# A change to a kernel

A Trainium2 kernel in raw Bass. Each change is traced through the code before it is run; then its result is given, and at the end why.

## The inputs

From the reference program:

~~~python
D_MODEL = 1024
BATCH = 1
SEQ = 512
DEPTH = 4
N_MIXERS = 3
N_HEADS = 16
HEAD_DIM = 64
Q_DIM = N_HEADS * HEAD_DIM
N_KV_HEADS = 4
GQA_GROUP = N_HEADS // N_KV_HEADS
WINDOW = 128
BLOCK = 128
GMLP_WIDTH = D_MODEL
GMLP_CHUNK = 128
GMLP_GROUPS = 8
GMLP_GROUP_DIM = GMLP_WIDTH // GMLP_GROUPS
KV_RANK = 128
IDX_HEADS = 8
IDX_DIM = 64
TOPK_MAX = 256
REL_BUCKETS = 32
REL_MAX_DIST = 128
D_FF = 2816
CONV_WIDTH = 3
EPS = 1e-6
SWA_IN = (N_HEADS + 2 * N_KV_HEADS) * HEAD_DIM
DSA_SPLITS = (Q_DIM, Q_DIM + KV_RANK, Q_DIM + KV_RANK + IDX_HEADS * IDX_DIM, Q_DIM + KV_RANK + IDX_HEADS * IDX_DIM + IDX_DIM)
DSA_IN = DSA_SPLITS[3] + IDX_HEADS
kernel_name = 'hybrid_swa_gmlp_dsa_convffn'
~~~

The reference program's inputs, by name, type and shape:

~~~text
x: float32 [1, 512, 1024]
rel_bias: float32 [32, 16]
l0_norm_pre_mix: float32 [1024]
l0_norm_post_mix: float32 [1024]
l0_attn_w_in: float32 [1024, 1536]
l0_attn_sinks: float32 [16]
l0_attn_w_out: float32 [1024, 1024]
l0_norm_pre_ffn: float32 [1024]
l0_norm_post_ffn: float32 [1024]
l0_ffn_w_up: float32 [1024, 5632]
l0_ffn_conv_w: float32 [3, 5632]
l0_ffn_conv_b: float32 [5632]
l0_ffn_w_down: float32 [2816, 1024]
l1_norm_pre_mix: float32 [1024]
l1_norm_post_mix: float32 [1024]
l1_gmlp_w_in: float32 [1024, 2048]
l1_gmlp_ln_g: float32 [1024]
l1_gmlp_ln_b: float32 [1024]
l1_gmlp_w_s: float32 [8, 128, 128]
l1_gmlp_b_s: float32 [8, 128]
l1_gmlp_w_out: float32 [1024, 1024]
l1_norm_pre_ffn: float32 [1024]
l1_norm_post_ffn: float32 [1024]
l1_ffn_w_up: float32 [1024, 5632]
l1_ffn_conv_w: float32 [3, 5632]
l1_ffn_conv_b: float32 [5632]
l1_ffn_w_down: float32 [2816, 1024]
l2_norm_pre_mix: float32 [1024]
l2_norm_post_mix: float32 [1024]
l2_dsa_w_in: float32 [1024, 1736]
l2_dsa_kv_norm: float32 [128]
l2_dsa_kidx_norm: float32 [64]
l2_dsa_w_uk: float32 [128, 16, 64]
l2_dsa_w_uv: float32 [128, 16, 64]
l2_dsa_w_out: float32 [1024, 1024]
l2_norm_pre_ffn: float32 [1024]
l2_norm_post_ffn: float32 [1024]
l2_ffn_w_up: float32 [1024, 5632]
l2_ffn_conv_w: float32 [3, 5632]
l2_ffn_conv_b: float32 [5632]
l2_ffn_w_down: float32 [2816, 1024]
l3_norm_pre_mix: float32 [1024]
l3_norm_post_mix: float32 [1024]
l3_attn_w_in: float32 [1024, 1536]
l3_attn_sinks: float32 [16]
l3_attn_w_out: float32 [1024, 1024]
l3_norm_pre_ffn: float32 [1024]
l3_norm_post_ffn: float32 [1024]
l3_ffn_w_up: float32 [1024, 5632]
l3_ffn_conv_w: float32 [3, 5632]
l3_ffn_conv_b: float32 [5632]
l3_ffn_w_down: float32 [2816, 1024]
~~~

## The kernel

This version passes the check below. Parts that the changes do not touch are left out, as marked.

~~~python
import math
from contextlib import ExitStack
import numpy as np
import concourse.bass as bass
from concourse import mybir
P = 128
D = 1024
SEQ = 512
DEPTH = 4
KT = D // P
TT = SEQ // P
HEADS = 16
HD = 64
KV_HEADS = 4
PAIRS = HEADS // 2
FF = 2816
FFT = FF // P
GROUPS = 8
IDX_HEADS = 8
TOPK = 128
BUCKETS = 32
MAX_DIST = 128
EPS = 1e-6
RING = 4
RAW = 2
AHEAD = RING
KINDS = [i % 3 for i in range(DEPTH)]
IN_SLABS = {0: 12, 1: 16, 2: 16}
OUT_SLABS = D // P
UP_SLABS = 2 * FFT
LAYER_SLABS = [IN_SLABS[k] + OUT_SLABS + UP_SLABS + FFT for k in KINDS]
BASE = [sum(LAYER_SLABS[:i]) for i in range(DEPTH)]
SLABS = sum(LAYER_SLABS)
UNITS = PAIRS * TT
ATT = {0: 0, 2: 1, 3: 2}
MASKED = -1.0e30
FUTURE = -1.0e38
TAKEN = -3.0e38
REV = 384
def bucket_rows():
    dist = np.maximum(255 - np.arange(REV), 0)
    exact = BUCKETS // 2
    df = np.maximum(dist, 1).astype(np.float32)
    large = exact + (np.log(df / np.float32(exact)) / np.float32(math.log(MAX_DIST / exact))
                     * np.float32(BUCKETS - exact)).astype(np.int32)
    bucket = np.where(dist < exact, dist, np.minimum(large, BUCKETS - 1))
    return (np.arange(BUCKETS)[:, None] == bucket[None, :]).astype(np.float32)
def build(nc, slabs, x_in, gains, conv, sinks, rel_bias, onehot, wsT, ln_g, ln_b, b_s, kv_g, kidx_g, out):
    f32, f32r, bf16 = mybir.dt.float32, mybir.dt.float32r, mybir.dt.bfloat16
    ALU = mybir.AluOpType
    ACT = mybir.ActivationFunctionType
    AX = mybir.AxisListType
    bias_dram = nc.dram_tensor("bias_dram", [P, HEADS, 2 * P], f32, kind="Internal").ap()
    bias_rows = nc.dram_tensor("bias_rows", [HEADS, REV], f32, kind="Internal").ap()
    with ExitStack() as ctx:
        def sb(name, shape, dt=f32):
            return ctx.enter_context(nc.sbuf_tensor(name, shape, dt))
        def sem(name):
            return ctx.enter_context(nc.semaphore(name))
# ... lines 60 to 62 left out
        x = sb("x", [P, TT, D])
        h_hi = sb("h_hi", [P, KT, SEQ], f32r)
        h_lo = sb("h_lo", [P, KT, SEQ], f32r)
        act = sb("act", [P, 24, SEQ])
        a_hi = sb("a_hi", [P, 2, SEQ], f32r)
        a_lo = sb("a_lo", [P, 2, SEQ], f32r)
        vbuf = sb("vbuf", [P, TT, D])
        work = sb("work", [P, 4, D])
        bias = sb("bias", [P, HEADS, 2 * P])
        g_post = sb("g_post", [P, D])
# ... lines 73 to 75 left out
        halves = sb("halves", [P, 2, P])
        mask = sb("mask", [P, TT - 1, SEQ], bf16)
        ident = sb("ident", [P, P])
        ident16 = sb("ident16", [P, P], bf16)
        sink_sb = sb("sink_sb", [P, 2, HEADS])
        nsink = sb("nsink", [P, 2, HEADS])
        kv_gain = sb("kv_gain", [P, P])
        kidx_gain = sb("kidx_gain", [P, HD])
        rb_sb = sb("rb_sb", [BUCKETS, HEADS])
        ss = sb("ss", [P, 16])
# ... lines 86 to 100 left out
        ps = ctx.enter_context(nc.psum_tensor("ps", [P, 8, SEQ], f32))
# ... lines 102 to 130 left out
        xn_made = sem("xn_made")
        xn_T = sem("xn_T")
        h_hi_made = sem("h_hi_made")
        h_made = sem("h_made")
        tap2 = sem("tap2")
        tap1 = sem("tap1")
        tap0 = sem("tap0")
        silu_done = sem("silu_done")
        gated = sem("gated")
        a_hi_made = sem("a_hi_made")
        a_made = sem("a_made")
        kv_ready = sem("kv_ready")
        q_ev = sem("q_ev")
        q_staged = sem("q_staged")
        s_done = sem("s_done")
        s_added = sem("s_added")
        s_max = sem("s_max")
        negm_made = sem("negm_made")
        sm_ready = sem("sm_ready")
        p_made = sem("p_made")
        pT_done = sem("pT_done")
        pT_ev0 = sem("pT_ev0")
        pT_ev1 = sem("pT_ev1")
        dsum_made = sem("dsum_made")
        rden_made = sem("rden_made")
        o_done = sem("o_done")
        o_ev = sem("o_ev")
        oT_done = sem("oT_done")
        oT_ev = sem("oT_ev")
        v_ev = sem("v_ev")
        bn1 = sem("bn1")
        bn2 = sem("bn2")
        bn_ms = sem("bn_ms")
        bn_rt = sem("bn_rt")
        bn_r = sem("bn_r")
        ln1 = sem("ln1")
        ln2 = sem("ln2")
        ln_done = sem("ln_done")
        ws_masked = sem("ws_masked")
        u_ev = sem("u_ev")
        mix_done = sem("mix_done")
        mix_b = sem("mix_b")
        mix_u = sem("mix_u")
        ix_ss = sem("ix_ss")
# ... lines 175 to 192 left out
        K_AT, Q_AT, QI_AT, SC_AT, KI_AT = 8, 16, 0, 4, 7
        WS = act[:, 8:10, :].rearrange("p a (g t) -> p (a g) t", t=P)
        LNG = act[:, 10:12, :]
        LNB = act[:, 12:14, :]
        BS = act[:, 14:16, :].rearrange("p a (g t) -> p (a g) t", t=P)
        U_AT = 16
        EXTRA = 5
        def two(ap):
            return ap.rearrange("p (a b) -> p a b", a=2)
        def toks(t):
            return slice(t * P, (t + 1) * P)
        def lagged(i, j, lag):
            j -= lag
            if j < 0:
                if isinstance(i, int) and i == 0:
                    return None
                return i - 1, j + 2 * TT
            return i, j
        def unit_no(a, i, j):
            return 2 * TT * i + (UNITS * a + j)
        def keys(kind, b):
            return list(range(b + 1)) if kind == 2 else [t for t in (b - 1, b) if t >= 0]
        BODIES = PAIRS // 2
        block = ctx.enter_context(nc.Block())
        @block.sync
        def _(sp):
            for r in range(RAW):
                sp.dma_start(raw[:, r, :], slabs[r]).then_inc(raw_in[r], 16)
            with sp.Fori(1, SLABS // RAW) as i:
                for r in range(RAW):
                    sp.wait_ge(lo_made, RAW * i + (r - RAW + 1))
                    sp.dma_start(raw[:, r, :], slabs[RAW * i + r]).then_inc(raw_in[r], 16)
            sp.wait_ge(out_done, 16 * TT)
        @block.gpsimd
        def _(pool):
            pool.memset(ident[:, :], 0.0).then_inc(consts_made, 1)
            pool.memset(ident16[:, :], 0.0).then_inc(consts_made, 1)
            pool.wait_ge(consts_made, 2)
            for m in (ident, ident16):
                pool.affine_select(out=m[:, :], in_=m[:, :], compare_op=ALU.not_equal, fill=1.0, base=0,
                                   pattern=[[-1, P]], channel_multiplier=1).then_inc(consts_made, 1)
            def mask_bias(a, kind):
                pool.wait_ge(bias_in, 16 * (a + 1))
                cur = bias[:, :, P:2 * P]
                pool.affine_select(out=cur, in_=cur, compare_op=ALU.is_ge, fill=MASKED, base=0,
                                   pattern=[[0, HEADS], [-1, P]], channel_multiplier=1).then_inc(bias_ready, 1)
                prev = bias[:, :, 0:P]
                if kind == 0:
                    pool.wait_ge(bias_ready, BIAS_READY[a] - 1)
                    pool.affine_select(out=prev, in_=prev, compare_op=ALU.is_gt, fill=MASKED, base=0,
                                       pattern=[[0, HEADS], [1, P]], channel_multiplier=-1).then_inc(bias_ready, 1)
            def stage_queries(a):
                pool.wait_ge(halves_made, 1)
                pool.wait_ge(q_ev, PAIRS * (a + 1))
                def body(i, first):
                    for j in range(2 * TT):
                        b = j % TT
                        if not (first and j < TT):
                            pool.wait_ge(s_done, unit_no(a, i, j) - TT + 1)
                        pool.wait_ge(halves_made, 1)
                        pool.tensor_tensor(q_stage[:, b, :, :],
                                           act[:, 2 * i + (Q_AT + j // TT), toks(b)].unsqueeze(1).to_broadcast([P, 2, P]),
                                           halves[:, :, :], ALU.mult).then_inc(q_staged, 1)
# ... lines 256 to 274 left out
        def _(sc):
            def split_hi(c, i=0):
                if isinstance(i, int) and c + 4 * i >= SLABS:
                    return
                sc.wait_ge(raw_in[c % RAW], 32 * i + 16 * (c // RAW + 1))
                if not (isinstance(i, int) and c + 4 * i < RING):
                    sc.wait_ge(w_used, 4 * i + (c - RING + 1))
                sc.activation(w_hi[:, c % RING, :], raw[:, c % RAW, :], ACT.Copy).then_inc(hi_made, 1)
            def load_gains(k):
                if k > 0:
                    sc.wait_ge(xn_made, TT * k)
                    sc.dma_start(g_post[:, :], gains[2 * k - 1].partition_broadcast(P)).then_inc(gains_in, 16)
                if k < 2 * DEPTH:
                    sc.dma_start(g_pre[:, :], gains[2 * k].partition_broadcast(P)).then_inc(gains_in, 16)
            def make_bias(part):
                if part == 0:
                    sc.wait_ge(rows_sb, 1)
                    sc.dma_start(bias_rows, act[0:HEADS, 1, 0:REV]).then_inc(rows_out, 16)
                elif part == 1:
                    sc.wait_ge(rows_out, 16)
                    rows = bass.AP(bias_rows.tensor, P - 1, [[REV, HEADS], [-1, P], [1, 2 * P]])
                    sc.dma_start(bias_dram.rearrange("q h s -> h q s"), rows).then_inc(rows_out, 16)
                else:
                    sc.wait_ge(rows_out, 32)
                    load_bias()
            def load_bias():
                sc.dma_start(bias[:, :, :], bias_dram).then_inc(bias_in, 16)
            def norms(k, n):
                post, pre = k > 0, k < 2 * DEPTH
                def sq_post(t):
                    if t < TT - 1:
                        sc.wait_ge(m_done, (TT - 1) * (k - 1) + t + 1)
                    else:
                        sc.wait_ge(w_used, n)
                    if t == 2 and pre:
                        sc.wait_ge(pre_ss, TT * k + 2)
                    elif t > 0:
                        sc.wait_ge(post_ss, TT * (k - 1) + t)
                    sc.activation(two(work[:, 1, :]), ps[:, 2 * t:2 * t + 2, :], ACT.Square,
                                  accum_out=ss[:, t:t + 1]).then_inc(post_ss, 1)
                def root_post(t):
                    sc.wait_ge(post_ms, TT * (k - 1) + t + 1)
                    sc.activation(rt[:, t:t + 1], ms[:, t:t + 1], ACT.Sqrt).then_inc(post_rt, 1)
                def sq_pre(t):
                    if post:
                        sc.wait_ge(x_new, TT * (k - 1) + t + 1)
                    else:
                        sc.wait_ge(x_loaded[t], 16)
                    if post and t in (0, 2):
                        sc.wait_ge(post_ss, TT * (k - 1) + t + 2)
                    elif t > 0:
                        sc.wait_ge(pre_ss, TT * k + t)
                    sc.activation(work[:, 1, :], x[:, t, :], ACT.Square,
                                  accum_out=ss[:, 4 + t:5 + t]).then_inc(pre_ss, 1)
                def root_pre(t):
                    sc.wait_ge(pre_ms, TT * k + t + 1)
                    sc.activation(rt[:, 4 + t:5 + t], ms[:, 4 + t:5 + t], ACT.Sqrt).then_inc(pre_rt, 1)
                def hi(t):
                    sc.wait_ge(xn_T, TT * k + t + 1)
                    sc.activation(h_hi[:, :, toks(t)], ps[:, 2 * t:2 * t + 2, :].rearrange(
                        "p a (k t) -> p (a k) t", t=P), ACT.Copy).then_inc(h_hi_made, 1)
                def store(t):
                    sc.wait_ge(x_new, TT * (k - 1) + t + 1)
                    sc.dma_start(out[0, toks(t), :], x[:, t, :]).then_inc(out_done, 16)
                for t in (0, 2):
# ... lines 340 to 361 left out
                    if pre:
                        sq_pre(t + 1)
                        root_pre(t + 1)
                    if not pre:
                        store(t)
                        store(t + 1)
                if pre:
                    if not post:
                        hi(2)
                    hi(3)
            def down(n0, tiles, ready, r0, first=False):
                def a_part(c, i=0):
                    sc.wait_ge(ready, 4 * i + (r0 + c + 1))
                    if not (isinstance(i, int) and 4 * i + c < 2):
                        sc.wait_ge(w_used, 4 * i + (n0 + c - 1))
                    sc.wait_ge(consts_in, 16 * EXTRA)
                    sc.activation(a_hi[:, c % 2, :], act[:, 4 * i + c, :], ACT.Copy).then_inc(a_hi_made, 1)
                if first:
                    a_part(0)
                    a_part(1)
                    return
                loops = (tiles - 2) // 4 if n0 + tiles < SLABS else (tiles - AHEAD) // 4
                if loops < 2:
                    loops = 0
                if loops:
                    with sc.Fori(0, loops) as i:
                        for j in range(4):
                            a_part(j + 2, i)
                            split_hi(n0 + j + AHEAD, i)
                for c in range(4 * loops, tiles - 2):
                    a_part(c + 2)
                    split_hi(n0 + c + AHEAD)
            def attention(L):
                a, kind = ATT[L], KINDS[L]
                def evac_pT(i, j):
                    u, b, par = unit_no(a, i, j), j % TT, j % 2
                    w = len(keys(kind, b)) * P
                    sc.wait_ge(pT_done, u + 1)
                    if not (isinstance(i, int) and i == 0 and j < 2):
                        sc.wait_ge(o_done, u - 1)
                    sc.activation(work[:, 2 + par, 0:w], ps[:, 4, 0:w], ACT.Copy).then_inc(pT_ev0, 1)
                def exps(i, j):
                    u, b, par = unit_no(a, i, j), j % TT, j % 2
                    w = len(keys(kind, b)) * P
                    sc.wait_ge(sm_ready, u + 1)
                    for e in range(2):
                        s = work[:, par, e * SEQ:e * SEQ + w]
                        last = sc.activation(s, s, ACT.Exp, bias=negm[:, par, e:e + 1],
                                             accum_out=den[:, par, e:e + 1])
                    if kind == 0:
                        last = sc.activation(es[:, par, :], es_in[:, par, :], ACT.Exp)
                    last.then_inc(p_made, 1)
                def evac_oT(i, j):
                    u = unit_no(a, i, j)
                    sc.wait_ge(oT_done, u + 1)
                    sc.wait_ge(consts_in, 16 * EXTRA)
                    sc.activation(act[:, 2 * i + j // TT, :], ps[:, 7, :], ACT.Copy).then_inc(oT_ev, 1)
                def step(i, j, fresh=True):
                    if (v := lagged(i, j, 2)) and (fresh or j < 2):
                        evac_pT(*v)
                    if fresh:
                        exps(i, j)
                    if (v := lagged(i, j, 4)) and v[1] % TT == TT - 1:
                        evac_oT(*v)
                for j in range(2 * TT):
# ... lines 427 to 431 left out
                for j in range(4):
                    step(BODIES, j, fresh=False)
            def swa_in(L):
                n, a = BASE[L], ATT[L]
                for c in range(4):
                    split_hi(n + c + AHEAD)
                for m in range(PAIRS):
                    sc.wait_ge(w_used, n + 4 + m + 1)
                    sc.activation(act[:, Q_AT + m, :], ps[:, 4 + m % 4, :], ACT.Copy, scale=HD ** -0.5).then_inc(q_ev, 1)
                    split_hi(n + 4 + m + AHEAD)
                    if L == 0 and m < 3:
                        make_bias(m)
# ... lines 444 to 460 left out
            def dsa_in(L):
# ... lines 462 to 464 left out
                for t in range(TT):
                    sc.activation(work[:, 1, toks(t)], pin[:, t, 0:P], ACT.Square, accum_out=ss[:, 8 + t:9 + t])
                for t in range(TT):
                    last = sc.activation(work[:, 1, SEQ + HD * t:SEQ + HD * t + HD], pin[:, t, P:P + HD], ACT.Square,
                                         accum_out=ss[:, 12 + t:13 + t])
                last.then_inc(ix_ss, 1)
# ... lines 471 to 474 left out
                for m in range(IDX_HEADS // 2):
                    sc.wait_ge(w_used, n + 2 + m + 1)
                    sc.activation(act[:, QI_AT + m, :], ps[:, 2 + m, :], ACT.Copy).then_inc(qi_ev, 1)
                    split_hi(n + 2 + m + AHEAD)
                sc.wait_ge(ix_T, 1)
                sc.activation(a_hi[:, 0, :], ps[:, 6, :], ACT.Copy).then_inc(c_hi_made, 1)
                for r in range((TT - 1) * IDX_HEADS):
                    w = (r // IDX_HEADS + 2) * P
                    sc.wait_ge(isc_mm, r + 1)
                    if r >= 2:
                        sc.wait_ge(isc_sum, r - 1)
                    sc.activation(work[:, 1, SEQ * (r % 2):SEQ * (r % 2) + w], ps[:, 4 + r % 4, 0:w],
                                  ACT.Relu).then_inc(isc_relu, 1)
                for o in range(16):
                    if o % 8 == 7:
                        sc.wait_ge(w_used, n + 6 + o // 8 + 1)
                    else:
                        sc.wait_ge(kvp_mm, o // 8 * 7 + o % 8 + 1)
                    dst = act[:, K_AT + o, :] if o < 8 else vbuf[:, (o - 8) // 2, (o % 2) * SEQ:(o % 2 + 1) * SEQ]
                    sc.activation(dst, ps[:, o % 4, :], ACT.Copy).then_inc(kvp_ev, 1)
                    if o % 8 == 7:
                        split_hi(n + 6 + o // 8 + AHEAD)
                for m in range(PAIRS):
                    sc.wait_ge(w_used, n + 8 + m + 1)
                    sc.activation(act[:, Q_AT + m, :], ps[:, 4 + m % 4, :], ACT.Copy, scale=HD ** -0.5).then_inc(q_ev, 1)
                    split_hi(n + 8 + m + AHEAD)
            def ffn_up(L, n0):
                def pair(c, i=0):
                    par = c % 2
                    n = 4 * i + (n0 + 2 * c)
                    for e in range(2):
                        sc.wait_ge(w_used, n + e + 1)
                        if not e and not (isinstance(i, int) and i == 0):
                            sc.wait_ge(gated, 2 * i + (FFT * L + c - 1))
                        sc.wait_ge(consts_in, 16 * EXTRA)
# ... lines 510 to 513 left out
                    sc.wait_ge(tap0, 4 * i + (UP_SLABS * L + 2 * c + 1))
                    sc.activation(work[:, par, 0:SEQ], work[:, par, 0:SEQ], ACT.Silu).then_inc(silu_done, 1)
                    split_hi(n0 + 2 * c + 1 + AHEAD, i)
                for c in range(2):
# ... lines 518 to 565 left out
        def _(ve):
            def split_lo(c, i=0):
                if isinstance(i, int) and c + 4 * i >= SLABS:
                    return
                ve.wait_ge(hi_made, 4 * i + (c + 1))
                ve.tensor_tensor(w_lo[:, c % RING, :], raw[:, c % RAW, :], w_hi[:, c % RING, :].bitcast(f32),
                                 ALU.subtract).then_inc(lo_made, 1)
            def norms(k, n):
# ... lines 574 to 579 left out
                def ms_post(t):
                    ve.wait_ge(post_ss, p0 + t + 1)
                    ve.tensor_scalar(ms[:, t:t + 1], ss[:, t:t + 1], 1.0 / D, EPS, ALU.mult, ALU.add).then_inc(post_ms, 1)
                def add(t):
                    ve.wait_ge(post_rt, p0 + t + 1)
                    ve.reciprocal(rinv[:, t:t + 1], rt[:, t:t + 1]).then_inc(post_r, 1)
                    ve.wait_ge(post_r, p0 + t + 1)
                    ve.scalar_tensor_tensor(two(work[:, 0, :]), ps[:, 2 * t:2 * t + 2, :], rinv[:, t:t + 1],
                                            two(g_post[:, :]), ALU.mult, ALU.mult).then_inc(post_y, 1)
                    ve.wait_ge(post_y, p0 + t + 1)
                    ve.tensor_tensor(x[:, t, :], x[:, t, :], work[:, 0, :], ALU.add).then_inc(x_new, 1)
                def ms_pre(t):
                    ve.wait_ge(pre_ss, q0 + t + 1)
                    ve.tensor_scalar(ms[:, 4 + t:5 + t], ss[:, 4 + t:5 + t], 1.0 / D, EPS,
                                     ALU.mult, ALU.add).then_inc(pre_ms, 1)
                def norm(t):
                    ve.wait_ge(pre_rt, q0 + t + 1)
                    ve.reciprocal(rinv[:, 4 + t:5 + t], rt[:, 4 + t:5 + t]).then_inc(pre_r, 1)
                    ve.wait_ge(pre_r, q0 + t + 1)
                    ve.scalar_tensor_tensor(work[:, 2 + t % 2, :], x[:, t, :], rinv[:, 4 + t:5 + t], g_pre[:, :],
                                            ALU.mult, ALU.mult).then_inc(xn_made, 1)
                def lo(t):
                    ve.wait_ge(h_hi_made, q0 + t + 1)
                    ve.tensor_tensor(h_lo[:, :, toks(t)], ps[:, 2 * t:2 * t + 2, :].rearrange(
                        "p a (k t) -> p (a k) t", t=P), h_hi[:, :, toks(t)].bitcast(f32), ALU.subtract).then_inc(h_made, 1)
# ... lines 605 to 619 left out
                if post:
                    add(2)
                    ms_post(3)
                if not pre:
                    add(3)
                    return
                split_lo(n + 2)
                ms_pre(2)
# ... lines 628 to 633 left out
                norm(3)
                if not post:
                    lo(2)
                lo(3)
            def down(n0, tiles, a0, first=False):
                def a_part(c, i=0):
                    ve.wait_ge(a_hi_made, 4 * i + (a0 + c + 1))
                    ve.tensor_tensor(a_lo[:, c % 2, :], act[:, 4 * i + c, :], a_hi[:, c % 2, :].bitcast(f32),
                                     ALU.subtract).then_inc(a_made, 1)
                if first:
                    a_part(0)
                    a_part(1)
                    return
                loops = (tiles - 2) // 4 if n0 + tiles < SLABS else (tiles - AHEAD) // 4
                if loops < 2:
                    loops = 0
                if loops:
                    with ve.Fori(0, loops) as i:
                        for j in range(4):
                            a_part(j + 2, i)
                            split_lo(n0 + j + AHEAD, i)
                for c in range(4 * loops, tiles - 2):
                    a_part(c + 2)
                    split_lo(n0 + c + AHEAD)
            def attention(L):
                a, kind = ATT[L], KINDS[L]
                def add_bias(i, j):
                    u, b, par = unit_no(a, i, j), j % TT, j % 2
                    w = len(keys(kind, b)) * P
                    near = min(w, 2 * P)
                    tail = w - near
                    h = 4 * i + 2 * (j // TT)
                    s = work[:, par, :].rearrange("p (e c) -> p e c", e=2)
                    ve.wait_ge(s_done, u + 1)
                    if not (isinstance(i, int) and i == 0 and j < 2):
                        ve.wait_ge(pT_done, u - 1)
                    ve.wait_ge(bias_ready, BIAS_READY[a])
                    last = ve.tensor_tensor(s[:, :, tail:w], ps[:, 2 * par:2 * par + 2, tail:w],
                                            bias[:, bass.ds(h, 2), 2 * P - near:2 * P], ALU.add)
                    if tail:
                        last = ve.tensor_tensor(s[:, :, 0:tail], ps[:, 2 * par:2 * par + 2, 0:tail],
                                                bias[:, bass.ds(h, 2), 0:1].to_broadcast([P, 2, tail]), ALU.add)
                    last.then_inc(s_added, 1)
                def maxima(i, j):
                    u, b, par = unit_no(a, i, j), j % TT, j % 2
                    w = len(keys(kind, b)) * P
                    s = work[:, par, :].rearrange("p (e c) -> p e c", e=2)
                    ve.wait_ge(s_added, u + 1)
                    ve.tensor_reduce(mx[:, par, :], s[:, :, 0:w], AX.X, ALU.max).then_inc(s_max, 1)
                def negated(i, j):
                    u, par, h, w0 = unit_no(a, i, j), j % 2, 4 * i + 2 * (j // TT), a // 2
                    ve.wait_ge(s_max, u + 1)
                    if kind == 0:
                        ve.wait_ge(nsink_made, 1)
                        ve.scalar_tensor_tensor(negm[:, par, :], mx[:, par, :], -1.0, nsink[:, w0, bass.ds(h, 2)],
                                                ALU.mult, ALU.min).then_inc(negm_made, 1)
                    else:
                        ve.tensor_scalar(negm[:, par, :], mx[:, par, :], -1.0, None, ALU.mult).then_inc(sm_ready, 1)
                def sink_in(i, j):
                    par, h, w0 = j % 2, 4 * i + 2 * (j // TT), a // 2
                    ve.wait_ge(negm_made, unit_no(w0, i, j) + 1)
                    ve.tensor_tensor(es_in[:, par, :], negm[:, par, :], sink_sb[:, w0, bass.ds(h, 2)],
                                     ALU.add).then_inc(sm_ready, 1)
                def evac_pT(i, j):
                    u, b, par = unit_no(a, i, j), j % TT, j % 2
                    w = len(keys(kind, b)) * P
                    ve.wait_ge(pT_done, u + 1)
                    if not (isinstance(i, int) and i == 0 and j < 2):
                        ve.wait_ge(o_done, u - 1)
                    ve.tensor_copy(work[:, 2 + par, SEQ:SEQ + w], ps[:, 5, 0:w]).then_inc(pT_ev1, 1)
                def total(i, j):
                    u, par = unit_no(a, i, j), j % 2
                    ve.wait_ge(p_made, u + 1)
                    ve.tensor_tensor(dsum[:, par, :], den[:, par, :], es[:, par, :], ALU.add).then_inc(dsum_made, 1)
                def reciprocals(i, j):
                    u, par = unit_no(a, i, j), j % 2
                    if kind == 0:
                        ve.wait_ge(dsum_made, unit_no(a // 2, i, j) + 1)
                    else:
                        ve.wait_ge(p_made, u + 1)
                    if not (isinstance(i, int) and i == 0 and j < 2):
                        ve.wait_ge(o_ev, u - 1)
                    of = dsum if kind == 0 else den
                    ve.reciprocal(rden[:, par, :], of[:, par, :]).then_inc(rden_made, 1)
                def evac_o(i, j):
                    u, par = unit_no(a, i, j), j % 2
                    ve.wait_ge(o_done, u + 1)
                    ve.wait_ge(rden_made, u + 1)
                    if not (isinstance(i, int) and i == 0 and j < 2):
                        ve.wait_ge(oT_done, u - 1)
                    ve.tensor_tensor(o_sb[:, par, :].rearrange("p (e d) -> p e d", e=2),
                                     ps[:, 6, 0:P].rearrange("p (e d) -> p e d", e=2),
                                     rden[:, par, :].unsqueeze(2).to_broadcast([P, 2, HD]), ALU.mult).then_inc(o_ev, 1)
                def step(i, j, fresh=True):
                    one = lagged(i, j, 1) if fresh or j < 1 else None
                    two_ = lagged(i, j, 2) if fresh or j < 2 else None
                    three = lagged(i, j, 3) if fresh or j < 3 else None
                    if fresh:
                        add_bias(i, j)
                    if three:
                        evac_o(*three)
                    if fresh:
                        maxima(i, j)
                    if one and kind == 0:
                        total(*one)
                    if fresh:
                        negated(i, j)
                    if one:
                        reciprocals(*one)
                    if fresh and kind == 0:
                        sink_in(i, j)
                    if two_:
                        evac_pT(*two_)
                for j in range(2 * TT):
                    step(0, j)
                with ve.Fori(1, BODIES) as i:
                    for j in range(2 * TT):
                        step(i, j)
                down(BASE[L] + IN_SLABS[kind], OUT_SLABS, 30 * L, first=True)
                for j in range(3):
                    step(BODIES, j, fresh=False)
            def swa_in(L):
                n, a = BASE[L], ATT[L]
                for g in range(2):
                    ve.wait_ge(w_used, n + g + 1)
                    for e in range(2):
                        for half in range(2):
                            last = ve.tensor_copy(act[HD * half:HD * half + HD, K_AT + 2 * g + e, :],
                                                  ps[HD * e:HD * e + HD, g, :])
                    split_lo(n + g + AHEAD)
                ve.wait_ge(w_used, n + 4)
                ve.tensor_copy(vbuf[:, :, 0:256], ps[:, 2:4, :].rearrange("p a (t c) -> p (a t) c", c=256))\
                  .then_inc(kv_ready, 1)
                if L == 0:
                    ve.wait_ge(rows_mm, 1)
                    ve.tensor_copy(act[0:HEADS, 1, 0:REV], ps[0:HEADS, 7, 0:REV]).then_inc(rows_sb, 1)
                    ve.wait_ge(consts_in, 16 * EXTRA)
                    ve.tensor_scalar(nsink[:, :, :], sink_sb[:, :, :], -1.0, None, ALU.mult).then_inc(nsink_made, 1)
                split_lo(n + 2 + AHEAD)
                split_lo(n + 3 + AHEAD)
                for m in range(PAIRS):
                    split_lo(n + 4 + m + AHEAD)
            def gmlp_in(L):
# ... lines 777 to 781 left out
                for t in range(TT):
                    for q in range(2):
                        last = ve.bn_stats(bnst[:, t, q, :], vbuf[:, t, q * SEQ:(q + 1) * SEQ])
                last.then_inc(bn1, 1)
                ve.wait_ge(bn1, 1)
# ... lines 787 to 800 left out
                for t in range(TT):
                    ve.wait_ge(ln1, t + 1)
                    ve.tensor_tensor(two(vbuf[:, t, :]), two(vbuf[:, t, :]), LNG, ALU.mult).then_inc(ln2, 1)
                for t in range(TT):
                    ve.wait_ge(ln2, t + 1)
                    ve.tensor_tensor(two(vbuf[:, t, :]), two(vbuf[:, t, :]), LNB, ALU.add).then_inc(ln_done, 1)
                for g in range(4, GROUPS):
                    split_lo(n + 8 + g + AHEAD)
                for g in range(GROUPS):
                    tmp = work[:, 0, SEQ * (g % 2):SEQ * (g % 2) + SEQ]
                    ve.wait_ge(mix_done, g + 1)
                    ve.tensor_tensor(tmp.rearrange("p (n t) -> p n t", t=P),
# ... lines 813 to 819 left out
            def dsa_in(L):
                n, a = BASE[L], ATT[L]
                pin = ps[:, 0:2, :].rearrange("p a (t c) -> p (a t) c", c=256)
                cn = work[:, 0, 0:SEQ].rearrange("p (t c) -> p t c", c=P)
                kn = work[:, 0, SEQ:D].rearrange("p (t c) -> p t c", c=P)
                ve.wait_ge(ix_ss, 1)
                ve.tensor_scalar(ms[:, 8:12], ss[:, 8:12], 1.0 / P, EPS, ALU.mult, ALU.add)
                ve.tensor_scalar(ms[:, 12:16], ss[:, 12:16], 1.0 / HD, EPS, ALU.mult, ALU.add).then_inc(ix_ms, 1)
                ve.tensor_scalar(wi[:, :, :], pin[:, :, P + HD:P + HD + IDX_HEADS],
                                 IDX_HEADS ** -0.5 * HD ** -0.5, None, ALU.mult)
                ve.wait_ge(ix_rt, 1)
                ve.reciprocal(rinv[:, 8:16], rt[:, 8:16]).then_inc(ix_r, 1)
# ... lines 832 to 835 left out
                for t in range(TT):
                    for e in range(2):
                        last = ve.scalar_tensor_tensor(kn[:, t, HD * e:HD * e + HD], pin[:, t, P:P + HD],
                                                       rinv[:, 12 + t:13 + t], kidx_gain[:, :], ALU.mult, ALU.mult)
                last.then_inc(ix_n, 1)
# ... lines 841 to 846 left out
                for r in range((TT - 1) * IDX_HEADS):
                    b, h = r // IDX_HEADS + 1, r % IDX_HEADS
                    w = (b + 1) * P
                    score, relu = act[:, SC_AT + b - 1, 0:w], work[:, 1, SEQ * (r % 2):SEQ * (r % 2) + w]
                    ve.wait_ge(isc_relu, r + 1)
                    if h == 0:
                        ve.tensor_scalar(score, relu, wi[:, b, 0:1], None, ALU.mult).then_inc(isc_sum, 1)
                    else:
                        ve.wait_ge(isc_sum, r)
# ... lines 856 to 901 left out
            ve.memset(halves[0:HD, 0, :], 1.0)
            ve.memset(halves[HD:P, 1, :], 1.0).then_inc(halves_made, 1)
            split_lo(0)
            split_lo(1)
# ... lines 906 to 920 left out
        def _(pe):
            def forward(c, i, bank):
                s = c % RING
                pe.wait_ge(lo_made, 4 * i + (c + 1))
                for k in range(KT):
                    hi, lo = w_hi[:, s, k * P:(k + 1) * P], w_lo[:, s, k * P:(k + 1) * P]
                    pe.matmul(ps[:, bank, :], hi, h_hi[:, k, :], start=k == 0, stop=False)
                    pe.matmul(ps[:, bank, :], hi, h_lo[:, k, :], start=False, stop=False)
                    last = pe.matmul(ps[:, bank, :], lo, h_hi[:, k, :], start=False, stop=k == KT - 1)
                last.then_inc(w_used, 1)
            def forward_half(n, bank, half):
                s, two_tiles = n % RING, slice(half * 2 * P, (half + 1) * 2 * P)
                for k in range(KT):
                    hi, lo = w_hi[:, s, k * P:(k + 1) * P], w_lo[:, s, k * P:(k + 1) * P]
                    o = ps[:, bank, two_tiles]
                    pe.matmul(o, hi, h_hi[:, k, two_tiles], start=k == 0, stop=False)
                    pe.matmul(o, hi, h_lo[:, k, two_tiles], start=False, stop=False)
                    last = pe.matmul(o, lo, h_hi[:, k, two_tiles], start=False, stop=k == KT - 1)
                if half:
                    last.then_inc(w_used, 1)
            def forward_pair_tile(n, bank, t):
                s = n % RING
                o = ps[:, bank + t // 2, 256 * (t % 2):256 * (t % 2) + 256]
                for k in range(KT):
                    hi, lo = h_hi[:, k, toks(t)], h_lo[:, k, toks(t)]
                    whi, wlo = w_hi[:, s:s + 2, k * P:(k + 1) * P], w_lo[:, s:s + 2, k * P:(k + 1) * P]
                    pe.matmul(o, hi, whi, start=k == 0, stop=False)
                    pe.matmul(o, hi, wlo, start=False, stop=False)
                    last = pe.matmul(o, lo, whi, start=False, stop=k == KT - 1)
                if t == TT - 1:
                    last.then_inc(w_used, 2)
            def forward_pair(n, bank):
                pe.wait_ge(lo_made, n + 2)
                for t in range(TT):
                    forward_pair_tile(n, bank, t)
            def down(n0, tiles, a0, free):
                def block_of(c, i, t, first=False, final=False):
                    s = (n0 + c) % RING
                    hi, lo = a_hi[:, c % 2, toks(t)], a_lo[:, c % 2, toks(t)]
                    for a, w, begin, end in ((hi, w_hi, first, False), (hi, w_lo, False, False), (lo, w_hi, False, final)):
                        for half in range(2):
                            last = pe.matmul(ps[:, 2 * t + half, :], a, w[:, s, half * SEQ:(half + 1) * SEQ],
                                             start=begin, stop=end)
                    return last
                def arrived(c, i=0):
                    pe.wait_ge(a_made, 4 * i + (a0 + c + 1))
                    pe.wait_ge(lo_made, 4 * i + (n0 + c + 1))
                def tile(c, i=0):
                    arrived(c, i)
                    first = isinstance(i, int) and c + 4 * i == 0
                    for t in ((2, 3, 0, 1) if first else range(TT)):
                        if first and t in free:
                            pe.wait_ge(*free[t])
                        last = block_of(c, i, t, first=first)
                    last.then_inc(w_used, 1)
# ... lines 976 to 992 left out
            def norms_and(k, n, kinds):
                def transposes(t):
                    pe.wait_ge(xn_made, TT * k + t + 1)
                    for q in range(KT):
                        last = pe.transpose(ps[:, 2 * t + q // 4, (q % 4) * P:(q % 4 + 1) * P],
                                            work[:, 2 + t % 2, q * P:(q + 1) * P], ident[:, :])
                    last.then_inc(xn_T, 1)
                def part(g, half):
                    if kinds[g]:
                        forward_pair_tile(n + 2 * g, 2 * g, 2 * half)
                    else:
                        forward_half(n + 2 * g, 2 * g, half)
                    if g == 1 and half == 0:
                        transposes(2)
                    if kinds[g]:
                        forward_pair_tile(n + 2 * g, 2 * g, 2 * half + 1)
                    else:
                        forward_half(n + 2 * g + 1, 2 * g + 1, half)
                transposes(0)
                transposes(1)
                pe.wait_ge(lo_made, n + 2)
                pe.wait_ge(h_made, TT * k + 2)
                part(0, 0)
                pe.wait_ge(lo_made, n + 4)
                part(1, 0)
                transposes(3)
                pe.wait_ge(h_made, TT * k + 4)
                part(0, 1)
                part(1, 1)
            def attention(L):
                a, kind = ATT[L], KINDS[L]
                kv_there = (mask_made, TT - 1) if kind == 2 else (kv_ready, a // 2 + 1)
                def scores(i, j):
                    u, b, par = unit_no(a, i, j), j % TT, j % 2
                    t0, w = keys(kind, b)[0], len(keys(kind, b)) * P
                    kv = i if kind == 0 else 2 * i + j // TT
                    pe.wait_ge(q_staged, u + 1)
                    if not (isinstance(i, int) and i == 0 and j < 2):
                        pe.wait_ge(s_added, u - 1)
                    pe.wait_ge(*kv_there)
                    for e in range(2):
                        o = ps[:, 2 * par + e, 0:w]
                        masked = kind == 2 and b > 0
                        if masked:
                            pe.matmul(o, ident16[:, :], mask[:, b - 1, 0:w], start=True, stop=False)
                        last = pe.matmul(o, q_stage[:, b, e, :], act[:, kv + K_AT, t0 * P:t0 * P + w],
                                         start=not masked, stop=True)
                    last.then_inc(s_done, 1)
                def transposes(i, j):
                    u, b, par = unit_no(a, i, j), j % TT, j % 2
                    pe.wait_ge(p_made, u + 1)
                    if not (isinstance(i, int) and i == 0 and j < 1):
                        pe.wait_ge(pT_ev0, u)
                        pe.wait_ge(pT_ev1, u)
                    for e in range(2):
                        for t in range(len(keys(kind, b))):
                            last = pe.transpose(ps[:, 4 + e, toks(t)],
                                                work[:, par, e * SEQ + t * P:e * SEQ + (t + 1) * P], ident[:, :])
                    last.then_inc(pT_done, 1)
                def values(i, j):
                    u, b, par = unit_no(a, i, j), j % TT, j % 2
                    tiles = keys(kind, b)
                    pe.wait_ge(pT_ev0, u + 1)
                    pe.wait_ge(pT_ev1, u + 1)
                    if not (isinstance(i, int) and i == 0 and j < 1):
                        pe.wait_ge(o_ev, u)
                    pe.wait_ge(*kv_there)
                    for e in range(2):
                        col = HD * i if kind == 0 else 4 * HD * i + HD * (2 * (j // TT) + e)
                        for q, t in enumerate(tiles):
                            last = pe.matmul(ps[:, 6, HD * e:HD * e + HD],
                                             work[:, 2 + par, e * SEQ + q * P:e * SEQ + (q + 1) * P],
                                             vbuf[:, t, bass.ds(col, HD)], start=q == 0, stop=q == len(tiles) - 1)
                    last.then_inc(o_done, 1)
                def out_T(i, j):
                    u, b, par = unit_no(a, i, j), j % TT, j % 2
                    pe.wait_ge(o_ev, u + 1)
                    if b == 0 and not (isinstance(i, int) and i == 0 and j < TT):
                        pe.wait_ge(oT_ev, 2 * i + (PAIRS * a + j // TT))
                    pe.transpose(ps[:, 7, toks(b)], o_sb[:, par, :], ident[:, :]).then_inc(oT_done, 1)
                def step(i, j, fresh=True):
                    if fresh:
                        scores(i, j)
                    if (v := lagged(i, j, 2)) and (fresh or j < 2):
                        transposes(*v)
                    if (v := lagged(i, j, 3)) and (fresh or j < 3):
                        values(*v)
                    if (v := lagged(i, j, 4)) and (fresh or j < 4):
                        out_T(*v)
                for j in range(2 * TT):
                    step(0, j)
                with pe.Fori(1, BODIES) as i:
                    for j in range(2 * TT):
                        step(i, j)
                for j in range(4):
                    step(BODIES, j, fresh=False)
            def swa_in(L):
                n, a = BASE[L], ATT[L]
                if L == 0:
                    pe.wait_ge(rows_in, 32)
                    pe.matmul(ps[0:HEADS, 7, 0:REV], rb_sb[:, :], act[0:BUCKETS, 0, 0:REV], start=True, stop=True)\
                      .then_inc(rows_mm, 1)
                for m in range(PAIRS):
                    if L == 0 and m == 3:
                        pe.wait_ge(rows_sb, 1)
                    if m >= 4:
                        pe.wait_ge(q_ev, PAIRS * a + m - 3)
                    forward(n + 4 + m, 0, 4 + m % 4)
            def gmlp_in(L):
                n = BASE[L]
                def mix(g):
                    pe.wait_ge(ln_done, TT)
                    pe.wait_ge(ws_masked, 1)
                    if g >= 4:
                        pe.wait_ge(mix_b, g - 3)
                    for c in range(TT):
                        last = pe.matmul(ps[:, 4 + g % 4, toks(c)], vbuf[:, c, g * P:(g + 1) * P], WS[:, g, :],
                                         start=True, stop=True)
                    last.then_inc(mix_done, 1)
# ... lines 1112 to 1124 left out
            def dsa_in(L):
# ... lines 1126 to 1129 left out
                for part in range(2):
                    for t in range(TT):
                        last = pe.transpose(ps[:, 6 + part, toks(t)],
                                            work[:, 0, part * SEQ + t * P:part * SEQ + (t + 1) * P], ident[:, :])
                last.then_inc(ix_T, 1)
                pe.wait_ge(qi_ev, IDX_HEADS // 2)
                pe.wait_ge(c_made, 1)
                for r in range((TT - 1) * IDX_HEADS):
                    b, h = r // IDX_HEADS + 1, r % IDX_HEADS
                    e = HD * (h % 2)
                    if r >= 4:
                        pe.wait_ge(isc_relu, r - 3)
                    pe.matmul(ps[:, 4 + r % 4, 0:(b + 1) * P], act[e:e + HD, QI_AT + h // 2, toks(b)],
                              act[e:e + HD, KI_AT, 0:(b + 1) * P], start=True, stop=True).then_inc(isc_mm, 1)
                for o in range(16):
                    slab, m = n + 6 + o // 8, o % 8
# ... lines 1146 to 1154 left out
                    else:
                        cols = slice((m % 2) * SEQ, (m % 2 + 1) * SEQ)
                        parts = [(a_hi[:, 0, toks(m // 2)], w_hi[:, s, cols]), (a_hi[:, 0, toks(m // 2)], w_lo[:, s, cols]),
                                 (a_lo[:, 0, toks(m // 2)], w_hi[:, s, cols])]
# ... lines 1159 to 1169 left out
            def ffn_up(L, n0):
                def pair(c, i=0):
                    par = c % 2
                    pe.wait_ge(tap0, 4 * i + (UP_SLABS * L + 2 * c - 2))
                    forward(n0 + 2 * c, i, 2 * par)
                    forward(n0 + 2 * c + 1, i, 2 * par + 1)
                with pe.Fori(1, FFT // 2) as i:
                    for c in range(2):
                        pair(c, i)
# ... lines 1179 to 1197 left out
BIAS_READY = [2, 3, 5]
def lay_out(inputs):
    def forward(w):
        n = w.shape[1] // P
        return list(w.reshape(KT, P, n, P).transpose(2, 1, 0, 3).reshape(n, P, D))
    def down(w):
        return list(w.reshape(-1, P, D))
    get = {k: np.asarray(v) for k, v in inputs.items()}
    slabs = []
    for L, kind in enumerate(KINDS):
# ... lines 1208 to 1239 left out
def kernel(**inputs):
    import concourse.bacc as bacc
    from concourse.bass_utils import run_bass_kernel_spmd
    nc = bacc.Bacc("TRN2", target_bir_lowering=False, num_devices=1, dynamic_dma_scratch_size=8192)
    arrays = lay_out(inputs)
    args = [nc.dram_tensor(n, a.shape, mybir.dt.from_np(a.dtype), kind="ExternalInput").ap() for n, a in arrays.items()]
    out = nc.dram_tensor("out", (1, SEQ, D), mybir.dt.float32, kind="ExternalOutput").ap()
    build(nc, *args, out)
    r = run_bass_kernel_spmd(nc, [arrays], core_ids=[0])
    return r.results[0]["out"]
~~~

## The check

Each version is built for the chip and then run in the instruction-level simulator with its race detector on. The run must end, and the outputs must be finite and agree with the reference within bounds. A version can fail by a data race, a semaphore race, a deadlock, NaN or inf, wrong values, a read of memory that it has not written, or a refusal by the build. The simulator fills memory that was never written with NaN and refuses most reads of bytes that still belong to an earlier tile.

## Change 1, to the kernel above

~~~diff
--- before.py
+++ after.py
@@ -149,8 +149,7 @@
         sm_ready = sem("sm_ready")
         p_made = sem("p_made")
         pT_done = sem("pT_done")
-        pT_ev0 = sem("pT_ev0")
-        pT_ev1 = sem("pT_ev1")
+        pT_ev = sem("pT_ev")
         dsum_made = sem("dsum_made")
         rden_made = sem("rden_made")
         o_done = sem("o_done")
@@ -399,7 +398,7 @@
                     sc.wait_ge(pT_done, u + 1)
                     if not (isinstance(i, int) and i == 0 and j < 2):
                         sc.wait_ge(o_done, u - 1)
-                    sc.activation(work[:, 2 + par, 0:w], ps[:, 4, 0:w], ACT.Copy).then_inc(pT_ev0, 1)
+                    sc.activation(two(work[:, 2 + par, :])[:, :, 0:w], ps[:, 4:6, 0:w], ACT.Copy).then_inc(pT_ev, 1)
                 def exps(i, j):
                     u, b, par = unit_no(a, i, j), j % TT, j % 2
                     w = len(keys(kind, b)) * P
@@ -694,13 +693,6 @@
                     ve.wait_ge(negm_made, unit_no(w0, i, j) + 1)
                     ve.tensor_tensor(es_in[:, par, :], negm[:, par, :], sink_sb[:, w0, bass.ds(h, 2)],
                                      ALU.add).then_inc(sm_ready, 1)
-                def evac_pT(i, j):
-                    u, b, par = unit_no(a, i, j), j % TT, j % 2
-                    w = len(keys(kind, b)) * P
-                    ve.wait_ge(pT_done, u + 1)
-                    if not (isinstance(i, int) and i == 0 and j < 2):
-                        ve.wait_ge(o_done, u - 1)
-                    ve.tensor_copy(work[:, 2 + par, SEQ:SEQ + w], ps[:, 5, 0:w]).then_inc(pT_ev1, 1)
                 def total(i, j):
                     u, par = unit_no(a, i, j), j % 2
                     ve.wait_ge(p_made, u + 1)
@@ -722,28 +714,25 @@
                     if not (isinstance(i, int) and i == 0 and j < 2):
                         ve.wait_ge(oT_done, u - 1)
                     ve.tensor_tensor(o_sb[:, par, :].rearrange("p (e d) -> p e d", e=2),
-                                     ps[:, 6, 0:P].rearrange("p (e d) -> p e d", e=2),
+                                     ps[:, 6, P * par:P * par + P].rearrange("p (e d) -> p e d", e=2),
                                      rden[:, par, :].unsqueeze(2).to_broadcast([P, 2, HD]), ALU.mult).then_inc(o_ev, 1)
                 def step(i, j, fresh=True):
                     one = lagged(i, j, 1) if fresh or j < 1 else None
-                    two_ = lagged(i, j, 2) if fresh or j < 2 else None
                     three = lagged(i, j, 3) if fresh or j < 3 else None
                     if fresh:
                         add_bias(i, j)
-                    if three:
-                        evac_o(*three)
                     if fresh:
                         maxima(i, j)
                     if one and kind == 0:
                         total(*one)
                     if fresh:
                         negated(i, j)
+                    if fresh and kind == 0:
+                        sink_in(i, j)
+                    if three:
+                        evac_o(*three)
                     if one:
                         reciprocals(*one)
-                    if fresh and kind == 0:
-                        sink_in(i, j)
-                    if two_:
-                        evac_pT(*two_)
                 for j in range(2 * TT):
                     step(0, j)
                 with ve.Fori(1, BODIES) as i:
@@ -1042,8 +1031,7 @@
                     u, b, par = unit_no(a, i, j), j % TT, j % 2
                     pe.wait_ge(p_made, u + 1)
                     if not (isinstance(i, int) and i == 0 and j < 1):
-                        pe.wait_ge(pT_ev0, u)
-                        pe.wait_ge(pT_ev1, u)
+                        pe.wait_ge(pT_ev, u)
                     for e in range(2):
                         for t in range(len(keys(kind, b))):
                             last = pe.transpose(ps[:, 4 + e, toks(t)],
@@ -1052,15 +1040,14 @@
                 def values(i, j):
                     u, b, par = unit_no(a, i, j), j % TT, j % 2
                     tiles = keys(kind, b)
-                    pe.wait_ge(pT_ev0, u + 1)
-                    pe.wait_ge(pT_ev1, u + 1)
-                    if not (isinstance(i, int) and i == 0 and j < 1):
-                        pe.wait_ge(o_ev, u)
+                    pe.wait_ge(pT_ev, u + 1)
+                    if not (isinstance(i, int) and i == 0 and j < 2):
+                        pe.wait_ge(o_ev, u - 1)
                     pe.wait_ge(*kv_there)
                     for e in range(2):
                         col = HD * i if kind == 0 else 4 * HD * i + HD * (2 * (j // TT) + e)
                         for q, t in enumerate(tiles):
-                            last = pe.matmul(ps[:, 6, HD * e:HD * e + HD],
+                            last = pe.matmul(ps[:, 6, P * par + HD * e:P * par + HD * e + HD],
                                              work[:, 2 + par, e * SEQ + q * P:e * SEQ + (q + 1) * P],
                                              vbuf[:, t, bass.ds(col, HD)], start=q == 0, stop=q == len(tiles) - 1)
                     last.then_inc(o_done, 1)
~~~

### Trace

1. The diff, hunk by hunk.
 - Semaphores: `pT_ev0` and `pT_ev1` become one `pT_ev`.
 - ScalarE `evac_pT`: one activation over `ps[:, 4:6, 0:w]` into both halves of `work[:, 2 + par, :]`.
 - VectorE: `evac_pT` is deleted, with its waits on `pT_done` and `o_done`.
 - VectorE `evac_o`: reads bank 6 at columns `P * par` to `P * par + P`.
 - VectorE `step`: `evac_o` moves below `negated` and `sink_in`, still above `reciprocals`; `two_` goes.
 - TensorE `transposes`: waits on `pT_ev` alone.
 - TensorE `values`: the wait becomes `o_ev >= u - 1` from j = 2 on, and the output goes to the bank 6 half chosen by `par`.

2. Is the new activation legal and the same size on both sides? `two(work[:, 2 + par, :])` is [128, 2, 512], cut to [128, 2, w]; `ps[:, 4:6, 0:w]` is [128, 2, w]. With kind 2 and b = 3, w = 512, a full bank for each e. Row e lands at offset `e * SEQ`, which is where `values` reads `e * SEQ + q * P`. ScalarE may read PSUM and write SBUF, and the dtype is fp32. The bytes once written by VectorE now come under the same name from ScalarE.

3. Is `work[:, 2 + par, :]` protected against overwriting before its reader is done? For u = 4, ScalarE waits `o_done >= 3`, so `values(2)`, the last reader of that parity, has finished. `values(4)` waits `pT_ev >= 5`, which is `evac_pT(4)`. That closes both halves.

4. Are banks 4 and 5 protected? `transposes(4)` waits `pT_ev >= 4`, so the joint read for unit 3 is complete before either bank is rewritten. `evac_pT(4)` waits `pT_done >= 5`, attached to the last transpose; the Trainium skill's TensorE page states that matmuls complete in program order. Closed.

5. Can the reordered VectorE step deadlock? Take a middle step, 6.
 - VectorE: `add_bias(6)` needs `s_done` 7 and `pT_done` 5. `evac_o(3)` needs `o_done` 4, `rden_made` 4 and `oT_done` 2. `reciprocals(5)` needs `o_ev` 4, just supplied by `evac_o(3)`.
 - TensorE step 6: `scores(6)` needs `s_added` 5; `transposes(4)` needs `p_made` 5 and `pT_ev` 4; `values(3)` needs `pT_ev` 4 and `o_ev` 2; `out_T(2)` needs `o_ev` 3, from VectorE step 5.
 - ScalarE step 6: `evac_pT(4)` needs `pT_done` 5 and `o_done` 3; `exps(6)` needs `sm_ready` 7, from VectorE step 6 before `evac_o(3)`.
 Each need is supplied by an earlier step, or earlier within a step, with no cycle. In the first trips `lagged` returns None. In the tail, VectorE steps j = 0 to 2 of `BODIES` drain units 29, 30 and 31, and TensorE has four tail steps. No hang shows.

6. Do the small buffers survive the move? `rden[par]` is rewritten by `reciprocals(5)` after `o_ev >= 4`, so `evac_o(3)` has read it. `o_sb[par]` in `evac_o(3)` waits `oT_done >= 2`, so `out_T(1)` is done. `es_in[par]` from `sink_in(6)` follows `total(5)`, which waits `p_made >= 6`, covering `exps(4)`. `negm` for kind 2 is covered by `pT_done >= 5` in `add_bias(6)`, which needs `p_made` 5. These close.

7. Are the bank 6 bytes themselves safe? Unit 4 writes columns 0 to 127 and waits `o_ev >= 3`, so `evac_o(2)` has read them. Unit 5 writes columns 128 to 255 and waits `o_ev >= 4`, covering `evac_o(3)`. Each `start` clears written bits over the bank, but TensorE has finished the previous unit's accumulation by then, so no open sum is lost. By bytes the two halves are disjoint and ordered.

8. Is bank 6 safe as a bank? Both halves lie in the one bank `ps[:, 6, :]`, on all 128 partitions. The Trainium skill's PSUM page says a TensorE write and a VectorE read in the same bank and quadrant collide even at disjoint columns, and that the hardware does not arbitrate. So `evac_o(3)` must be ordered against `values(4)`. The old line `pe.wait_ge(o_ev, u)` gave `o_ev >= 4`, meaning `evac_o(3)` done. The new line gives `o_ev >= 3`, only `evac_o(2)`.

9. Does another chain order that pair? `values(4)` is in TensorE step 7.
 - `scores(7)` there needs `s_added` 6: `add_bias(5)`, VectorE step 5.
 - `transposes(5)` needs `p_made` 6: `exps(5)`, fed by `sm_ready` 6, VectorE step 5.
 - `pT_ev >= 5` is `evac_pT(4)`, which needs `pT_done` 5 and `o_done` 3.
 - `q_staged` 8 depends on `s_done`, from TensorE itself.
 `evac_o(3)` is in VectorE step 6, later than all of these. `out_T(3)`, which does wait `o_ev >= 4`, is issued after `values(4)`. In the other direction `evac_o(3)` waits only `o_done >= 4`, which is `values(3)`. The pair is unordered both ways.

10. How often does it arise? At u = 1 no `o_ev` wait remains (j < 2), so `values(1)` is free against `evac_o(0)`; from there on it holds for each consecutive pair, in all three attentions. Moving `evac_o` behind the maxima and sink work delays the read, widening the overlap.

11. Do later users of the banks lose an order? The last `out_T` waits for the last `o_ev`, so TensorE passes bank 6 on only when read. Part of `down` is left out, including its `free` table, so that is not judged.

12. Weighing: banks 4 and 5, the SBUF halves and the step order hold. The fault is bank 6, where TensorE writes one half while VectorE may read the other with nothing between them. It is met in the first attention's opening units. The doubt left is whether the detector works by bank or by bytes; the check names a PSUM bank conflict as a data race. The forecast is a bank conflict between `values(u)` and `evac_o(u - 1)`.

Verdict before the run: it fails with a data race (chance of passing: 24 in 100).

### Result

The version failed with a data race.

~~~text
PsumBankConflict: PSUM bank conflict (core 0): DVE READ(ps) and the earlier PE WRITE(ps) both use PSUM bank 6, partitions 0-31, and nothing orders them: the earlier instruction is PE instruction #443 and engine DVE is only synchronized with PE instructions through #433.
Prior Instruction I-7083 :  PE Matmult out=[dt.float32@ps_set+3264:[[4096, 128], [1, 64]]] in=[dt.float32@vbuf_set+1024:[[4096, 128], [1, 64]], dt.float32@work_set+3712:[[4096, 128], [1, 128]]] start_tensor_calc=False stop_tensor_calc=True tile_size=(128, 128) tile_position=(0, 0)  update:S[o_done]++1
Current Instruction I-3333 : DVE TensorTensor wait:S[rden_made]>=1 out=[dt.float32@o_sb_set:[[256, 128], [1, 128]]] in=[dt.float32@ps_set+3072:[[4096, 128], [1, 128]], dt.float32@rden_set:[[4, 128], [1, 2], [0, 64]]] op=AluOpType.mult  update:S[o_ev]++1
~~~

## Trying a fix

Steps 8 to 10 found it. I-7083 writes +3264, unit 1's e = 1 columns; I-3333 reads +3072, waiting `rden_made` 1: `evac_o(0)`. Both use bank 6. All eight banks are taken, so `values` needs `o_ev >= u` back, from unit 1; the column split can stay.

~~~diff
--- before.py
+++ after.py
@@ -1042,6 +1042,6 @@
                     tiles = keys(kind, b)
                     pe.wait_ge(pT_ev, u + 1)
-                    if not (isinstance(i, int) and i == 0 and j < 2):
-                        pe.wait_ge(o_ev, u - 1)
+                    if not (isinstance(i, int) and i == 0 and j < 1):
+                        pe.wait_ge(o_ev, u)
                     pe.wait_ge(*kv_there)
                     for e in range(2):
~~~

With `o_ev >= u`, `values(u)` follows `evac_o(u - 1)`, and `evac_o(u)` still follows `values(u)` through `o_done`, so bank 6 is ordered both ways. The new risk is a deadlock with the later `evac_o`: `values(3)` in TensorE step 6 needs `evac_o(2)` from VectorE step 5, which needs only work of step 5 or earlier. The tail keeps that lag. Left-out lines around `down` remain the main doubt, a small one. Chance of passing: 90 in 100.

The patched version passed the check.

The run confirms that the restored wait orders bank 6. The patched version, not run on a chip, cures the fault. It gives up the overlap of `values(u)` with `evac_o(u - 1)`; the column split stays but no longer decouples them. "All eight banks are taken, so `values` needs `o_ev >= u` back" is too strong for kind 0, whose scores use at most 256 of 512 columns in banks 0 to 3. Packing them could free banks.

## Why change 1 failed

The rule comes from the message and from the Trainium skill's PSUM page: two engines that access the same bank and quadrant at the same time collide, even at disjoint columns. Before the change, `pe.wait_ge(o_ev, u)` in `values` kept TensorE out of the bank until the previous unit had been read.

A chip would be harmed too whenever the two accesses overlap in time: that page measures an error and wrong reads. Not run on a chip.

The trace in hindsight. The forecast was right, and by the real cause. Step 8 decided it, and step 10 named the very pair, `values(1)` against `evac_o(0)`.

Step 9 has one false phrase: "`evac_o(3)` waits only `o_done >= 4`". The code also waits `rden_made >= 4` and `oT_done >= 2`; the latter reaches `out_T(1)`, issued before `values(4)`, so the conclusion stands.

Step 12 is false where it says "the check names a PSUM bank conflict as a data race": the printed check lists a data race and does not mention PSUM banks. The result settles that step's doubt: the detector reports two accesses that share no byte, so it does not go by bytes alone. "In all three attentions" in step 10 is shown by the failing run for the first attention alone. Step 11 set aside the left-out part of `down`; the patched version passed with that part as it was.

To carry over. When a PSUM result is double-buffered and its wait relaxed by one turn, check that the two buffers are in different banks or different 32-partition quadrants, or that another wait still orders the two engines. Unordered accesses by any two of TensorE, VectorE and ScalarE to one bank and quadrant can collide even at disjoint columns.
